# A change to a kernel

A Trainium2 kernel in Tile. Each change is traced through the code before it is run; then its result is given, and at the end why.

## The inputs

From the reference program:

~~~python
D_MODEL = 2048
BATCH = 1
SEQ = 256
DEPTH = 2
C_A = 512
H_B = 16
HEAD_DIM = 64
C_B = H_B * HEAD_DIM
C_C = 512
POOL_WINDOWS = (2, 4, 8, 16)
N_POOL_GROUPS = len(POOL_WINDOWS)
C_G = C_C // N_POOL_GROUPS
MIX_WIDTH = C_A + C_B + C_C
IN_WIDTH = 2 * C_A + 3 * C_B + C_C
CONV_WIDTH = 31
CONV_HALF = CONV_WIDTH // 2
DILATED_PATTERNS = ((128, 1), (512, 4), (2048, 16))
ATTN_BLOCK = 64
ROT_DIM = HEAD_DIM // 4
ROPE_THETA = 500000.0
FFN_HIDDEN = int(math.ceil((8 * D_MODEL / 3) / 256) * 256)
EPS = 1e-6
NEG = -1e30
kernel_name = "hybrid_conv_dilatedattn_pool_encoder"
_drawn_inputs = setup_inputs
def setup_inputs(seed: int = 0) -> dict:
    key = jax.random.key(seed)
    ks = jax.random.split(key, 20)
    f32 = jnp.float32
    def nrm(k, shape, scale):
        return jax.random.normal(k, shape, f32) * scale
    def gain(k, shape):
        return 1.0 + 0.05 * jax.random.normal(k, shape, f32)
    return {
        "x": jax.random.normal(ks[0], (BATCH, SEQ, D_MODEL), f32),
        "w_in": nrm(ks[1], (DEPTH, D_MODEL, IN_WIDTH), D_MODEL ** -0.5),
        "conv_w": nrm(ks[2], (DEPTH, CONV_WIDTH, C_A), CONV_WIDTH ** -0.5),
        "conv_b": nrm(ks[3], (DEPTH, C_A), 0.02),
        "conv_ln_g": gain(ks[4], (DEPTH, C_A)),
        "conv_ln_b": nrm(ks[5], (DEPTH, C_A), 0.02),
        "pool_w": nrm(ks[6], (DEPTH, N_POOL_GROUPS, C_G, C_G), C_G ** -0.5),
        "pool_scale": gain(ks[7], (DEPTH, C_C)),
        "g_mix": gain(ks[8], (DEPTH, MIX_WIDTH)),
        "w_out": nrm(ks[9], (DEPTH, MIX_WIDTH, D_MODEL), MIX_WIDTH ** -0.5),
        "g_pre_mix": gain(ks[10], (DEPTH, D_MODEL)),
        "g_post_mix": gain(ks[11], (DEPTH, D_MODEL)),
        "g_pre_ffn": gain(ks[12], (DEPTH, D_MODEL)),
        "g_post_ffn": gain(ks[13], (DEPTH, D_MODEL)),
        "w_gate": nrm(ks[14], (DEPTH, D_MODEL, FFN_HIDDEN), D_MODEL ** -0.5),
        "w_up": nrm(ks[15], (DEPTH, D_MODEL, FFN_HIDDEN), D_MODEL ** -0.5),
        "w_down": nrm(ks[16], (DEPTH, FFN_HIDDEN, D_MODEL), FFN_HIDDEN ** -0.5),
    }
def setup_inputs(seed=0):
    import zlib
    import numpy as np
    out = dict(_drawn_inputs(seed))
    spreads = {}
    factors = {'conv_ln_b': 4.083}
    for name, (base, spread) in spreads.items():
        noise = np.random.default_rng([zlib.crc32(name.encode()), seed]).standard_normal(out[name].shape)
        drawn = base * np.exp(spread * noise) if base else spread * noise
        out[name] = __import__('jax').numpy.asarray(drawn.astype(out[name].dtype))
    for name, factor in factors.items():
        out[name] = (out[name] * factor).astype(out[name].dtype)
    return out
~~~

## The kernel

This version passes the check below.

~~~python
from contextlib import ExitStack
import concourse.bass as bass
import concourse.tile as tile
from concourse import mybir
from concourse._compat import with_exitstack
F32 = mybir.dt.float32
F32R = mybir.dt.float32r
AF = mybir.ActivationFunctionType
ALU = mybir.AluOpType
AX = mybir.AxisListType
P = 128
S = 256
NT = S // P
D = 2048
KD = D // P
DEPTH = 2
C_A = 512
C_B = 1024
HALF_B = C_B // 2
HD = 64
ROT = 16
NHH = HALF_B // HD
FFN = 5632
CW = 31
CPAD = CW // 2
EPS = 1e-6
NB = 512
WIN_POOL = (2, 4, 8, 16)
LAG = 4
LEAD = 2
AHEAD = 3
RING = 8
RAW = 4
WARM = 2
@with_exitstack
def hybrid_encoder_kernel(
    ctx: ExitStack,
    tc: tile.TileContext,
    x, w_in, conv_w, conv_b, conv_ln_g, conv_ln_b, pool_w, pool_scale, g_mix,
    w_out, g_pre_mix, g_post_mix, g_pre_ffn, g_post_ffn, w_gate, w_up, w_down,
    c_ident, c_mask, c_rope, c_pool, out,
):
    nc = tc.nc
    ctx.enter_context(tc.manual_schedule())
    cst = ctx.enter_context(tc.tile_pool(name="cst", bufs=1))
    xp = ctx.enter_context(tc.tile_pool(name="xp", bufs=1))
    s4 = ctx.enter_context(tc.tile_pool(name="s4", bufs=23))
    s2 = ctx.enter_context(tc.tile_pool(name="s2", bufs=6))
    sm = ctx.enter_context(tc.tile_pool(name="sm", bufs=3))
    rawp = ctx.enter_context(tc.tile_pool(name="rawp", bufs=RAW))
    hlp = ctx.enter_context(tc.tile_pool(name="hlp", bufs=RING))
    acc0 = ctx.enter_context(tc.tile_pool(name="acc0", bufs=2, space=bass.MemoryType.PSUM))
    acc1 = ctx.enter_context(tc.tile_pool(name="acc1", bufs=2, space=bass.MemoryType.PSUM))
    trp = ctx.enter_context(tc.tile_pool(name="trp", bufs=2, space=bass.MemoryType.PSUM))
    scp = ctx.enter_context(tc.tile_pool(name="scp", bufs=1, space=bass.MemoryType.PSUM))
    pop = ctx.enter_context(tc.tile_pool(name="pop", bufs=1, space=bass.MemoryType.PSUM))
    accp = (acc0, acc1)
    class Job:
        def __init__(self, w, c0, kts, stat, done):
            self.w, self.c0, self.kts, self.stat, self.done = w, c0, kts, stat, done
            self.ps = [None, None]
    groups = []
    segments = []
    def add_jobs(jobs):
        for job in jobs:
            n = len(job.kts)
            for i in range(0, n, 2):
                groups.append((job, i))
    raw_t = {}
    hl_t = {}
    ptr = {"dma": 0, "prep": 0}
    def emit_dma(g):
        job, i = groups[g]
        k0 = job.kts[i][0]
        assert job.kts[i + 1][0] == k0 + 1
        t = rawp.tile([P, 2, NB], F32, tag="raw", name="raw")
        nc.sync.dma_start(
            t,
            job.w[k0 * P : (k0 + 2) * P, job.c0 : job.c0 + NB].rearrange(
                "(k p) n -> p k n", p=P
            ),
        )
        raw_t[g] = t
    def emit_prep(g):
        raw = raw_t.pop(g)
        hl = hlp.tile([P, 2, 2, NB], F32R, tag="hl", name="hl")
        if g == 0:
            nc.vector.tensor_copy(hl[:, 0], raw)
        else:
            nc.scalar.activation(hl[:, 0], raw, AF.Copy)
        hl_t[g] = hl
        lows.append((raw, hl))
    lows = []
    def flush_low():
        while lows:
            raw, hl = lows.pop(0)
            nc.vector.tensor_tensor(hl[:, 1], raw, hl[:, 0].bitcast(F32), ALU.subtract)
    def pump(limit, tail, low=True):
        pump_high(limit, tail)
        if low:
            flush_low()
    def pump_high(limit, tail):
        while ptr["prep"] < min(limit, len(groups)) and ptr["prep"] < tail + RING:
            while ptr["dma"] < min(ptr["prep"] + RAW, len(groups)):
                emit_dma(ptr["dma"])
                ptr["dma"] += 1
            emit_prep(ptr["prep"])
            ptr["prep"] += 1
    def emit_mm(g, t):
        job, i = groups[g]
        n = len(job.kts)
        if i == 0:
            job.ps[t] = accp[t].tile([P, NB], F32, tag=f"acc{t}", name=f"acc{t}")
        ps = job.ps[t]
        hl = hl_t[g]
        for j in range(2):
            xh, xl = job.stat(t, job.kts[i + j][1])
            first = i + j == 0
            last = i + j == n - 1
            nc.tensor.matmul(ps, xh, hl[:, 0, j], start=first, stop=False)
            nc.tensor.matmul(ps, xh, hl[:, 1, j], start=False, stop=False)
            nc.tensor.matmul(ps, xl, hl[:, 0, j], start=False, stop=last)
        if t == 1:
            hl_t.pop(g)
        if i + 2 >= n:
            job.ps[t] = None
            job.done(t, ps)
    tasks = []
    clock = {"step": 0}
    def spawn(gen, delay=0):
        tasks.append([clock["step"] + delay, gen])
    def run_tasks():
        i = 0
        while i < len(tasks):
            due, gen = tasks[i]
            if due <= clock["step"]:
                try:
                    w = next(gen)
                    tasks[i][0] = clock["step"] + (w or 1)
                except StopIteration:
                    tasks.pop(i)
                    continue
            i += 1
        clock["step"] += 1
    used = {}
    def tr_free():
        k = clock["step"]
        if used.get(k):
            return False
        used[k] = True
        return True
    def rsqrt_sum(ss, cols, name):
        part = None
        for c in range(cols - 1):
            new = sm.tile([P, 1], F32, tag="part", name="part")
            if part is None:
                nc.gpsimd.tensor_scalar(new, ss[:, c : c + 1], EPS, None, ALU.add)
            else:
                nc.gpsimd.tensor_scalar(new, ss[:, c : c + 1], part, None, ALU.add)
            part = new
        ms = sm.tile([P, 1], F32, tag="ms", name="ms")
        nc.gpsimd.tensor_scalar(
            ms, ss[:, cols - 1 : cols], EPS if part is None else part, None, ALU.add
        )
        rs = sm.tile([P, 1], F32, tag=name, name=name)
        nc.gpsimd.tensor_tensor(rs, ms, half_neg, ALU.pow)
        return rs
    def sumsq(dst, src, n):
        junk = sm.tile([P, NB], mybir.dt.bfloat16, tag="scratch", name="junk", bufs=1)
        nc.scalar.activation(junk, src, AF.Square, scale=n ** -0.5, accum_out=dst)
    def transpose4(srcs, dst, gcol):
        pst = trp.tile([P, 4, P], F32, tag="tr", name="tr")
        for j in range(4):
            nc.tensor.transpose(pst[:, j], srcs[j], ident)
        if gcol is None:
            nc.scalar.activation(dst[:, 0], pst, AF.Copy)
            nc.vector.tensor_tensor(dst[:, 1], pst, dst[:, 0].bitcast(F32), ALU.subtract)
        else:
            for j in range(4):
                g = gT[:, gcol + j : gcol + j + 1]
                nc.scalar.activation(dst[:, 0, j], pst[:, j], AF.Copy, scale=g)
            for j in range(4):
                g = gT[:, gcol + j : gcol + j + 1]
                nc.vector.scalar_tensor_tensor(
                    dst[:, 1, j], pst[:, j], g, dst[:, 0, j].bitcast(F32),
                    ALU.mult, ALU.subtract,
                )
    def blocks4(ap):
        return [ap[:, j * P : (j + 1) * P] for j in range(4)]
    def hl_tile(name):
        return s4.tile([P, 2, 4, P], F32R, tag="s4", name=name)
    def buf4(name, shape=(P, NT, NB)):
        return s4.tile(list(shape), F32, tag="s4", name=name)
    xT = {}
    yT = {}
    yB = {}
    fT = {}
    rs_in = {}
    def stat_of(store):
        def stat(t, k):
            tl = store[t, k // 4]
            return tl[:, 0, k % 4], tl[:, 1, k % 4]
        return stat
    def xT_first(t, b):
        d = hl_tile("xT")
        transpose4(blocks4(xt[t, b]), d, 4 * b)
        xT[t, b] = d
    outs = {}
    oss = {}
    gpost = {}
    def load_gain(src, l, dst):
        for h in range(2):
            g = s4.tile([P, 2, NB], F32, tag="s4", name="gain")
            nc.sync.dma_start(
                g, src[l, h * 1024 : (h + 1) * 1024].rearrange("(a n) -> a n", a=2)
                .partition_broadcast(P)
            )
            dst[h] = g
    def out_chunk_final(t, n):
        o = outs[n][:, t]
        if n == 0:
            oss[t] = sm.tile([P, 4], F32, tag=f"oss{t}", name="oss")
        sumsq(oss[t][:, n : n + 1], o, D)
        gain = gpost[n // 2][:, n % 2]
        if n < 2 + (t == 0):
            nc.gpsimd.tensor_tensor(o, o, gain, ALU.mult)
            scaled[t, n] = o
        elif n == 2:
            scaled[t, n] = o
        else:
            og = s2.tile([P, NB], F32, tag="s2", name="og")
            nc.vector.tensor_tensor(og, o, gain, ALU.mult)
            scaled[t, n] = og
    scaled = {}
    rs_post = {}
    def residual_scale(t):
        rs_post[t] = rsqrt_sum(oss[t], 4, f"rsp{t}")
    def late_gain():
        o = scaled[1, 2]
        nc.vector.tensor_tensor(o, o, gpost[1][:, 0], ALU.mult)
    def x_update(t, n):
        nc.vector.scalar_tensor_tensor(
            xt[t, n], scaled[t, n], rs_post[t], xt[t, n], ALU.mult, ALU.add
        )
    def x_store(t, n):
        nc.sync.dma_start(
            out[0, t * P : (t + 1) * P, n * NB : (n + 1) * NB], xt[t, n]
        )
    def xT_next(t, n, gcol):
        d = hl_tile("xT")
        transpose4(blocks4(xt[t, n]), d, gcol + 4 * n)
        xT[t, n] = d
    ssx = {}
    def pre_sumsq(t, ns):
        if 0 in ns:
            ssx[t] = sm.tile([P, 4], F32, tag="ssx", name="ssx")
        for n in ns:
            sumsq(ssx[t][:, n : n + 1], xt[t, n], D)
    def pre_scale(t):
        ss = ssx[t]
        rs_in[t] = rsqrt_sum(ss, 4, f"rsin{t}")
    def mixer_jobs(l):
        st = {}
        bc = {}
        def load_layer():
            st["base"] = clock["step"] - 8
            pq = s4.tile([P, 2, NB], F32, tag="s4", name="pq")
            psc = pq[:, 0]
            nc.sync.dma_start(psc, pool_scale[l].partition_broadcast(P))
            pw = pq[:, 1].rearrange("p (g d) -> p g d", g=4)
            nc.sync.dma_start(pw, pool_w[l].rearrange("g c d -> c g d"))
            bc.update(psc=psc, pw=pw, pm=[])
            yield 3
            for t in range(NT):
                m = s4.tile([P, 4, S], F32, tag="s4", name="pm")
                nc.sync.dma_start(m, c_pool[:, t * P : (t + 1) * P].rearrange("g p s -> p g s"))
                bc["pm"].append(m)
                yield 4
            yield 8
            lnp = s4.tile([P, 2, NB], F32, tag="s4", name="lnp")
            nc.sync.dma_start(lnp[:, 0], conv_ln_g[l].partition_broadcast(P))
            nc.sync.dma_start(lnp[:, 1], conv_ln_b[l].partition_broadcast(P))
            bc["lnp"] = lnp
        def gate_done(t, ps):
            if t == 0:
                st["sig"] = buf4("sig")
            nc.scalar.activation(st["sig"][:, t], ps, AF.Sigmoid, scale=rs_in[t])
        def a_done(t, ps):
            if t == 0:
                st["h"] = buf4("h")
                st["hT"] = buf4("hT", (P, 4, S))
            nc.vector.scalar_tensor_tensor(
                st["h"][:, t], ps, rs_in[t], st["sig"][:, t], ALU.mult, ALU.mult
            )
            spawn(a_transpose(t), 2)
        def a_transpose(t):
            pst = trp.tile([P, 4, P], F32, tag="tr", name="tr")
            for j in range(4):
                nc.tensor.transpose(pst[:, j], st["h"][:, t, j * P : (j + 1) * P], ident)
            nc.scalar.activation(
                st["hT"][:, :, t * P : (t + 1) * P], pst, AF.Copy
            )
            if t == NT - 1:
                spawn(conv_task(), 1)
            return
            yield
        def conv_task():
            acc = buf4("cacc", (P, 4, S))
            n = 0
            for k in [CPAD] + [k for k in range(CW) if k != CPAD]:
                lo, hi = max(0, CPAD - k), min(S, S + CPAD - k)
                for c in range(4):
                    w = cwT[:, c, l * CW + k : l * CW + k + 1]
                    src = st["hT"][:, c, lo + k - CPAD : hi + k - CPAD]
                    if k == CPAD:
                        b = gT[:, G_CB + l * 4 + c : G_CB + l * 4 + c + 1]
                        nc.vector.tensor_scalar(acc[:, c], src, w, b, ALU.mult, ALU.add)
                    else:
                        nc.vector.scalar_tensor_tensor(
                            acc[:, c, lo:hi], src, w, acc[:, c, lo:hi], ALU.mult, ALU.add
                        )
                    n += 1
                    if n % 7 in (0, 3):
                        yield
            yA = buf4("yA")
            st["yA"] = yA
            for t in range(NT):
                yield 2
                pst = trp.tile([P, 4, P], F32, tag="tr", name="tr")
                for c in range(4):
                    nc.tensor.transpose(pst[:, c], acc[:, c, t * P : (t + 1) * P], ident)
                yield
                bs = sm.tile([P, 6], F32, tag="bs", name="bs")
                nc.vector.bn_stats(bs, pst.rearrange("p a b -> p (a b)"))
                mv = sm.tile([P, 2], F32, tag="mv", name="mv")
                nc.vector.bn_aggr(mv, bs)
                ve = sm.tile([P, 1], F32, tag="ve", name="ve")
                nc.gpsimd.tensor_scalar(ve, mv[:, 1:2], EPS, None, ALU.add)
                rstd = sm.tile([P, 1], F32, tag="rstd", name="rstd")
                nc.gpsimd.tensor_tensor(rstd, ve, half_neg, ALU.pow)
                yield
                y = yA[:, t]
                nc.vector.tensor_scalar(
                    y, pst.rearrange("p a b -> p (a b)"), mv[:, 0:1], rstd,
                    ALU.subtract, ALU.mult,
                )
                nc.vector.tensor_tensor(y, y, bc["lnp"][:, 0], ALU.mult)
                nc.vector.tensor_tensor(y, y, bc["lnp"][:, 1], ALU.add)
            yield 1
            for t in range(NT):
                nc.scalar.activation(yA[:, t], yA[:, t], AF.Silu)
            for t in range(NT):
                y = yA[:, t]
                ss = sm.tile([P, 1], F32, tag="ssA", name="ssA")
                sumsq(ss, y, C_A)
                rs = rsqrt_sum(ss, 1, "rsA")
                yield
                nc.scalar.activation(y, y, AF.Copy, scale=rs)
                yield
                while not tr_free():
                    yield
                d = hl_tile("yTA")
                transpose4(blocks4(y), d, G_MX + l * KD)
                yT[t, 0] = d
        def pool_done(t, ps):
            if t == 0:
                st["u"] = buf4("u")
            nc.scalar.activation(st["u"][:, t], ps, AF.Copy, scale=rs_in[t])
            if t == NT - 1:
                spawn(pool_task(), 2)
        def pool_task():
            pT = buf4("pT", (P, 4, S))
            for hf in range(2):
                pst = trp.tile([P, 2, S], F32, tag="tr", name="tr")
                for gi in range(2):
                    g = 2 * hf + gi
                    for t in range(NT):
                        nc.tensor.matmul(
                            pst[:, gi], st["u"][:, t, g * P : (g + 1) * P],
                            bc["pm"][t][:, g], start=t == 0, stop=t == NT - 1,
                        )
                nc.scalar.activation(pT[:, 2 * hf : 2 * hf + 2], pst, AF.Copy)
                yield
            yC = buf4("yC")
            yield
            for t in range(NT):
                pst = trp.tile([P, 4, P], F32, tag="tr", name="tr")
                for g in range(4):
                    nc.tensor.matmul(
                        pst[:, g], pT[:, g, t * P : (t + 1) * P], bc["pw"][:, g],
                        start=True, stop=True,
                    )
                y = yC[:, t]
                nc.vector.tensor_tensor(
                    y, pst.rearrange("p a b -> p (a b)"), bc["psc"], ALU.mult
                )
                ss = sm.tile([P, 1], F32, tag="ssC", name="ssC")
                sumsq(ss, y, C_A)
                rs = rsqrt_sum(ss, 1, "rsC")
                yield 2
                nc.scalar.activation(y, y, AF.Copy, scale=rs)
                yield
            while clock["step"] < st["base"] + 62:
                yield
            for t in range(NT):
                while not tr_free():
                    yield
                d = hl_tile("yTC")
                transpose4(blocks4(yC[:, t]), d, G_MX + l * KD + 12)
                yT[t, 3] = d
                yield
        def qk_done(which, hf):
            def done(t, ps):
                if t == 0:
                    st[which, hf] = buf4(which)
                    st[which + "T", hf] = [
                        s4.tile([P, 4, S], F32R, tag="s4", name=which + "T") for _ in range(2)
                    ]
                z = st[which, hf][:, t]
                nc.scalar.activation(z, ps, AF.Copy, scale=rs_in[t])
                zr = z.rearrange("p (h e) -> p h e", e=HD)[:, :, :ROT]
                pr = ps.rearrange("p (h e) -> p h e", e=HD)[:, :, :ROT]
                tab = sm.tile([P, 2, NHH, ROT], F32, tag="scratch", name="rtmp", bufs=1)
                for c in range(2):
                    cb = rope[:, t, c].unsqueeze(1).to_broadcast([P, NHH, ROT])
                    nc.vector.scalar_tensor_tensor(
                        tab[:, c], pr, rs_in[t], cb, ALU.mult, ALU.mult
                    )
                hr = ROT // 2
                nc.vector.tensor_tensor(
                    zr[:, :, :hr], tab[:, 0, :, :hr], tab[:, 1, :, hr:], ALU.subtract
                )
                nc.vector.tensor_tensor(
                    zr[:, :, hr:], tab[:, 0, :, hr:], tab[:, 1, :, :hr], ALU.add
                )
                used[clock["step"] + 3] = True
                spawn(qk_transpose(which, hf, t), 3)
            return done
        def qk_transpose(which, hf, t):
            pst = trp.tile([P, 4, P], F32, tag="tr", name="tr")
            for j in range(4):
                nc.tensor.transpose(
                    pst[:, j], st[which, hf][:, t, j * P : (j + 1) * P], ident
                )
            hi, lo = (a[:, :, t * P : (t + 1) * P] for a in st[which + "T", hf])
            nc.scalar.activation(hi, pst, AF.Copy)
            nc.vector.tensor_tensor(lo, pst, hi.bitcast(F32), ALU.subtract)
            return
            yield
        def v_done(hf):
            def done(t, ps):
                if t == 0:
                    st["v", hf] = [
                        s4.tile([P, NHH, 2, HD], F32R, tag="s4", name="v") for _ in range(NT)
                    ]
                v = st["v", hf][t].rearrange("p (g e) c d -> p g e c d", e=2)
                pv = ps.rearrange("p (g e d) -> p g e d", e=2, d=HD)
                for e in range(2):
                    hi, lo = v[:, :, e, e], v[:, :, e, 1 - e]
                    nc.scalar.activation(hi, pv[:, :, e], AF.Copy, scale=rs_in[t])
                    nc.vector.scalar_tensor_tensor(
                        lo, pv[:, :, e], rs_in[t], hi.bitcast(F32), ALU.mult, ALU.subtract
                    )
            return done
        def head_task(hf, h):
            qT, kT, v = st["qT", hf], st["kT", hf], st["v", hf]
            pr, r0 = h // 2, (h % 2) * HD
            sc = scp.tile([P, NT, S], F32, tag="sc", name="sc")
            pt = s2.tile([P, NT, S], F32, tag="s2", name="pt")
            mx = sm.tile([P, NT], F32, tag="mx", name="mx")
            den = sm.tile([P, NT], F32, tag="den", name="den")
            for t in range(NT):
                for i, (a, b) in enumerate(((0, 0), (0, 1), (1, 0))):
                    nc.tensor.matmul(
                        sc[:, t], qT[a][r0 : r0 + HD, pr, t * P : (t + 1) * P],
                        kT[b][r0 : r0 + HD, pr], start=i == 0, stop=i == 2,
                    )
            for t in range(NT):
                nc.vector.tensor_tensor_reduce(
                    pt[:, t], sc[:, t], mask[:, (1 - t) * P : (1 - t) * P + S], 1.0, -3.0e38, ALU.add, ALU.max,
                    accum_out=mx[:, t : t + 1],
                )
            nmx = sm.tile([P, NT], F32, tag="nmx", name="nmx")
            nc.gpsimd.tensor_scalar(nmx, mx, -(HD ** -0.5), None, ALU.mult)
            yield
            for t in range(NT):
                nc.scalar.activation(
                    pt[:, t], pt[:, t], AF.Exp, bias=nmx[:, t : t + 1], scale=HD ** -0.5,
                    accum_out=den[:, t : t + 1],
                )
            yield
            rden = sm.tile([P, NT], F32, tag="rden", name="rden")
            nc.vector.reciprocal(rden, den)
            for t in range(NT):
                nc.vector.tensor_scalar(pt[:, t], pt[:, t], rden[:, t : t + 1], None, ALU.mult)
            yield 2
            while not tr_free():
                yield
            pst = trp.tile([P, NT, S], F32, tag="tr", name="tr")
            for kt in range(NT):
                for t in range(NT):
                    nc.tensor.transpose(
                        pst[:, kt, t * P : (t + 1) * P], pt[:, t, kt * P : (kt + 1) * P], ident
                    )
            pT = [s2.tile([P, NT, S], F32R, tag="s2", name="pT") for _ in range(2)]
            nc.scalar.activation(pT[0], pst, AF.Copy)
            nc.vector.tensor_tensor(pT[1], pst, pT[0].bitcast(F32), ALU.subtract)
            yield 2
            if h % 2 == 0:
                st["po", hf] = pop.tile([P, 2, S], F32, tag="po", name="po")
            po = st["po", hf]
            n = 0
            for kt in range(NT):
                vv = v[kt][:, h].rearrange("p c d -> p (c d)")
                for b in range(2):
                    nc.tensor.matmul(
                        po[:, h % 2], vv, pT[b][:, kt], start=n == 0, stop=n == 3,
                    )
                    n += 1
            e = h % 2
            r, r2 = slice(e * HD, (e + 1) * HD), slice((1 - e) * HD, (2 - e) * HD)
            if e == 0:
                st["yv", hf] = s2.tile([P, 2, S], F32, tag="s2", name="yv")
            yv = st["yv", hf]
            nc.scalar.activation(yv[r, 1], po[r2, e], AF.Copy)
            nc.vector.tensor_tensor(yv[r, 0], po[r, e], yv[r, 1], ALU.add)
            if h % 2 == 0:
                return
            if pr == 0:
                yB[hf] = [s4.tile([P, 4, S], F32R, tag="s4", name="yB") for _ in range(2)]
            hi, lo = yB[hf]
            col = G_MX + l * KD + 4 + 4 * hf + pr
            sq = sq_acc
            if (hf, pr) != (0, 0):
                sq = s2.tile([P, S], F32, tag="s2", name="sq")
            y, g = yv[:, 0], gT[:, col : col + 1]
            nc.scalar.activation(hi[:, pr], y, AF.Copy, scale=g)
            nc.scalar.activation(sq, y, AF.Square)
            nc.vector.scalar_tensor_tensor(
                lo[:, pr], y, g, hi[:, pr].bitcast(F32), ALU.mult, ALU.subtract
            )
            if sq is not sq_acc:
                nc.gpsimd.tensor_tensor(sq_acc, sq_acc, sq, ALU.add)
            if hf == 1 and pr == 3:
                yield 2
                ssb = scp.tile([P, NT], F32, tag="sc", name="ssb")
                for t in range(NT):
                    nc.tensor.matmul(
                        ssb[:, t : t + 1], sq_acc[:, t * P : (t + 1) * P], ones,
                        start=True, stop=True,
                    )
                ms = sm.tile([P, NT], F32, tag="msb", name="msb")
                nc.vector.tensor_scalar(ms, ssb, 1.0 / C_B, EPS, ALU.mult, ALU.add)
                rs = sm.tile([P, NT], F32, tag="rsb", name="rsb")
                nc.gpsimd.tensor_tensor(
                    rs, ms, half_neg.to_broadcast([P, NT]), ALU.pow
                )
                for t in range(NT):
                    rs_b[t] = rs[:, t : t + 1]
        rs_b = {}
        def attn_task(hf, pace):
            for h in range(NHH):
                spawn(head_task(hf, h))
                yield pace[h % len(pace)]
        def v_last(hf, pace):
            base = v_done(hf)
            def done(t, ps):
                base(t, ps)
                if t == NT - 1:
                    spawn(attn_task(hf, pace), 1)
            return done
        def k_last(hf, pace):
            base = qk_done("k", hf)
            def done(t, ps):
                base(t, ps)
                if t == NT - 1:
                    spawn(attn_task(hf, pace), 5)
            return done
        kin = [(k, k) for k in range(KD)]
        sx = stat_of(xT)
        q0, k0, v0, p0 = 1024, 2048, 3072, 4096
        wl = w_in[l]
        jobs = [
            Job(wl, C_A, kin, sx, gate_done),
            Job(wl, 0, kin, sx, a_done),
            Job(wl, p0, kin, sx, pool_done),
            Job(wl, q0, kin, sx, qk_done("q", 0)),
            Job(wl, k0, kin, sx, qk_done("k", 0)),
            Job(wl, v0, kin, sx, v_last(0, (2,))),
            Job(wl, q0 + HALF_B, kin, sx, qk_done("q", 1)),
            Job(wl, k0 + HALF_B, kin, sx, k_last(1, (1, 2))),
            Job(wl, v0 + HALF_B, kin, sx, v_done(1)),
        ]
        def sy(t, k):
            if 4 <= k < 12:
                hi, lo = (a[:, k % 4, t * P : (t + 1) * P] for a in yB[k // 4 - 1])
                return hi, lo
            tl = yT[t, k // 4]
            return tl[:, 0, k % 4], tl[:, 1, k % 4]
        def ac_done(n):
            def done(t, ps):
                if t == 0:
                    outs[n] = buf4("out")
                nc.scalar.activation(outs[n][:, t], ps, AF.Copy)
            return done
        def b_done(n):
            def done(t, ps):
                o = outs[n][:, t]
                nc.vector.scalar_tensor_tensor(o, ps, rs_b[t], o, ALU.mult, ALU.add)
                out_chunk_final(t, n)
            return done
        ac = [(k, k) for k in (12, 13, 14, 15, 0, 1, 2, 3)]
        bb = [(k, k) for k in range(4, 12)]
        for n in range(4):
            jobs.append(Job(w_out[l], n * NB, ac, sy, ac_done(n)))
        for n in range(4):
            jobs.append(Job(w_out[l], n * NB, bb, sy, b_done(n)))
        return jobs, load_layer
    def ffn_jobs(l):
        sx = stat_of(xT)
        kin = [(k, k) for k in range(KD)]
        sg = {}
        jobs = []
        parts = ((0, 1, 2, 3), (4, 5, 6, 7), (8, 9, 10))
        def gate_done(t, ps):
            sg[t] = s2.tile([P, NB], F32, tag="s2", name="sg")
            nc.scalar.activation(sg[t], ps, AF.Silu, scale=rs_in[t])
        def up_done(c):
            def done(t, ps):
                f = sg.pop(t)
                nc.vector.scalar_tensor_tensor(f, ps, rs_in[t], f, ALU.mult, ALU.mult)
                def tr():
                    d = hl_tile("fT")
                    transpose4(blocks4(f), d, None)
                    fT[t, c] = d
                    return
                    yield
                spawn(tr(), 1)
            return done
        def stat_f(c0):
            def stat(t, k):
                tl = fT[t, c0 + k // 4]
                return tl[:, 0, k % 4], tl[:, 1, k % 4]
            return stat
        def down_done(pi, n):
            def done(t, ps):
                if pi == 0 and t == 0:
                    outs[n] = buf4("out")
                o = outs[n][:, t]
                if pi == 0:
                    nc.scalar.activation(o, ps, AF.Copy)
                else:
                    nc.vector.tensor_tensor(o, ps, o, ALU.add)
                if pi == len(parts) - 1:
                    out_chunk_final(t, n)
            return done
        for pi, cs in enumerate(parts):
            for c in cs:
                jobs.append(Job(w_gate[l], c * NB, kin, sx, gate_done))
                jobs.append(Job(w_up[l], c * NB, kin, sx, up_done(c)))
            kts = [(cs[0] * 4 + k, k) for k in range(4 * len(cs))]
            for n in range(4):
                jobs.append(Job(w_down[l], n * NB, kts, stat_f(cs[0]), down_done(pi, n)))
        return jobs
    G_MX, G_CB = KD, KD + DEPTH * KD
    G_FF = G_CB + DEPTH * 4
    G_PM = G_FF + DEPTH * KD
    NG = G_PM + (DEPTH - 1) * KD
    seg_info = []
    for l in range(DEPTH):
        jobs, load_layer = mixer_jobs(l)
        a = len(groups)
        add_jobs(jobs)
        seg_info.append((a, len(groups), load_layer, (g_post_mix, l), G_FF + l * KD))
        a = len(groups)
        add_jobs(ffn_jobs(l))
        nxt = G_PM + l * KD if l + 1 < DEPTH else None
        seg_info.append((a, len(groups), None, (g_post_ffn, l), nxt))
    warm = s2.tile([P, NB], F32, tag="s2", name="warm")
    nc.vector.memset(warm, 0.0)
    one3 = cst.tile([P, 3], F32, name="one3")
    tbl, half_neg, ones = (one3[:, i : i + 1] for i in range(3))
    nc.gpsimd.memset(tbl, 0.0)
    nc.scalar.activation(tbl, tbl, AF.Sigmoid)
    wps = scp.tile([P, NB], F32, tag="sc", name="wps")
    for i in range(WARM):
        nc.tensor.matmul(wps, warm[:, :P], warm, start=True, stop=True)
    nc.gpsimd.memset(half_neg, -0.5)
    nc.gpsimd.memset(ones, 1.0)
    sq_acc = cst.tile([P, S], F32, name="sq_acc")
    xt = {}
    for t in range(NT):
        for n in range(4):
            xt[t, n] = xp.tile([P, NB], F32, tag=f"x{t}{n}", name=f"x{t}{n}")
    def load_x(t, n):
        nc.sync.dma_start(
            xt[t, n], x[0, t * P : (t + 1) * P, n * NB : (n + 1) * NB]
        )
    ident = cst.tile([P, P], F32, name="ident")
    g0row = s2.tile([P, P], F32, tag="s2", name="g0row")
    nc.sync.dma_start(ident, c_ident)
    nc.scalar.dma_start(g0row[:KD], g_pre_mix[0].rearrange("(k p) -> k p", p=P))
    for n in range(4):
        for t in range(NT):
            load_x(t, n)
            g = 2 * n + t
            if g < RAW:
                emit_dma(g)
    ptr["dma"] = RAW
    gT = cst.tile([P, NG], F32, name="gT")
    cwT = cst.tile([P, 4, DEPTH * CW], F32, name="cwT")
    mask = cst.tile([P, 3 * P], F32, name="mask")
    rope = cst.tile([P, NT, 2, ROT], F32, name="rope")
    def setup_gains():
        pst = trp.tile([P, 4, P], F32, tag="tr", name="tr")
        nc.tensor.transpose(pst[:, 0, :KD], g0row[:KD], ident[:KD, :KD])
        nc.vector.tensor_copy(gT[:, :KD], pst[:, 0, :KD])
    rows = {}
    def load_setup():
        grow = s2.tile([P, P], F32, tag="s2", name="grow")
        cwrow = s2.tile([P, C_A], F32, tag="s2", name="cwrow")
        nc.sync.dma_start(grow[: DEPTH * KD], g_mix.rearrange("l (k p) -> (l k) p", p=P))
        nc.sync.dma_start(
            grow[DEPTH * KD : DEPTH * (KD + 4)], conv_b.rearrange("l (k p) -> (l k) p", p=P)
        )
        r = DEPTH * (KD + 4)
        nc.sync.dma_start(
            grow[r : r + DEPTH * KD], g_pre_ffn.rearrange("l (k p) -> (l k) p", p=P)
        )
        r += DEPTH * KD
        nc.sync.dma_start(
            grow[r : NG - KD], g_pre_mix[1:].rearrange("l (k p) -> (l k) p", p=P)
        )
        nc.sync.dma_start(cwrow[: DEPTH * CW], conv_w.rearrange("l k c -> (l k) c"))
        nc.sync.dma_start(rope, c_rope.rearrange("(t p) c r -> p t c r", p=P))
        nc.sync.dma_start(mask, c_mask)
        rows.update(grow=grow, cwrow=cwrow)
    def setup_rest():
        grow = rows["grow"]
        m = NG - KD
        pst = trp.tile([P, 4, P], F32, tag="tr", name="tr")
        nc.tensor.transpose(pst[:, 0, :m], grow[:m], ident[:m, :m])
        nc.vector.tensor_copy(gT[:, KD:NG], pst[:, 0, :m])
    def setup_conv():
        cwrow = rows["cwrow"]
        pst = trp.tile([P, 4, P], F32, tag="tr", name="tr")
        n = DEPTH * CW
        for c in range(4):
            nc.tensor.transpose(pst[:, c, :n], cwrow[:n, c * P : (c + 1) * P], ident[:n, :n])
        nc.vector.tensor_copy(cwT, pst[:, :, :n])
    setup_gains()
    def trailing(s, n, first_seg):
        if s >= n:
            return s - LEAD - LAG
        if s >= n - LEAD:
            return n - LEAD - LAG - 1
        if first_seg:
            return s - (1 if s < 12 else LAG)
        return s - LAG
    col = None
    for si, (g0, g1, load_layer, post, pre) in enumerate(seg_info):
        n = g1 - g0
        first_seg = si == 0
        last_seg = si == len(seg_info) - 1
        p1 = g0
        end = n + LEAD + LAG
        if first_seg:
            pump(g0 + 1, g0)
            xT_first(0, 0)
            xT_first(1, 0)
            pump(g0 + 2, g0)
        for s in range(end):
            t0 = g0 + s
            t1 = g0 + trailing(s, n, first_seg)
            if 7 <= s < n - 1:
                pump(t0 + 1 + AHEAD, p1)
            if s == n - 22:
                load_gain(*post, gpost)
            if not last_seg:
                if s == end - 1:
                    pump(g1 + 5, p1, low=False)
            if not first_seg and s in (3, 5, 7, 9):
                xT_next(1, (s - 3) // 2, col)
            if s < n:
                emit_mm(t0, 0)
            if s == n - 1:
                residual_scale(0)
            while p1 < g1 and p1 <= t1:
                emit_mm(p1, 1)
                p1 += 1
            if not last_seg and s == n + 2:
                xT_next(0, 0, pre)
                xT_next(0, 1, pre)
            if last_seg:
                if s == n - 1:
                    for c in range(4):
                        x_update(0, c)
                        x_store(0, c)
                if s == end - 1:
                    late_gain()
                    residual_scale(1)
                    for c in range(4):
                        x_update(1, c)
                        x_store(1, c)
            else:
                if s == n - 1:
                    pump(g1 + 2, p1)
                    x_update(0, 0)
                    x_update(0, 1)
                if s == n:
                    x_update(0, 2)
                    nc.scalar.activation(tbl, tbl, AF.Sigmoid if si % 2 else AF.Silu)
                    pump(g1 + 3, p1)
                if s == n + 1:
                    x_update(0, 3)
                if s == n + 2:
                    pump(g1 + 4, p1)
                if s == end - 1:
                    residual_scale(1)
            if first_seg:
                if s < 6:
                    xT_first(s % 2, s // 2 + 1)
                    pump(t0 + 3, p1)
                if s == 6:
                    pump(t0 + 4, p1)
                if s == 1:
                    load_setup()
                if s == 8:
                    setup_rest()
                if s == 10:
                    setup_conv()
                if s == 6:
                    pre_sumsq(0, range(4))
                    pre_scale(0)
                if s == 7:
                    pre_sumsq(1, range(4))
                    pre_scale(1)
            else:
                if s == 0:
                    flush_low()
                    x_update(1, 0)
                if s in (0, 2):
                    xT_next(0, 2 + s // 2, col)
                if s == 5:
                    late_gain()
                if s in (4, 6, 8):
                    x_update(1, s // 2 - 1)
                if s < 7:
                    pump(t0 + 1 + AHEAD, p1)
                if s < 4:
                    pre_sumsq(0, (s,))
                if s == 3:
                    pre_scale(0)
                if s in (5, 6, 8, 9):
                    pre_sumsq(1, (s - 5 - s // 8,))
                if s == 9:
                    pre_scale(1)
            if load_layer is not None and s == 8:
                spawn(load_layer())
            run_tasks()
        col = pre
    assert not tasks
_INS = ["x", "w_in", "conv_w", "conv_b", "conv_ln_g", "conv_ln_b", "pool_w", "pool_scale",
        "g_mix", "w_out", "g_pre_mix", "g_post_mix", "g_pre_ffn", "g_post_ffn", "w_gate",
        "w_up", "w_down"]
_OUTS = [((1, 256, 2048), "float32")]
def _constants():
    import numpy as np
    ident = np.eye(P, dtype=np.float32)
    pos = np.arange(S)
    d = np.arange(-P, S)[None, :] - np.arange(P)[:, None]
    cnt = (np.abs(d) <= 64).astype(np.int64) + (d % 4 == 0) + (d % 16 == 0)
    mask = np.where(cnt > 0, 8.0 * np.log(np.maximum(cnt, 1)), -1e30).astype(np.float32)
    half = ROT // 2
    inv = np.float32(500000.0) ** (-np.arange(0, ROT, 2, dtype=np.float32) / np.float32(ROT))
    ang = (pos.astype(np.float32)[:, None] * inv.astype(np.float32)[None, :]).astype(np.float32)
    rope = np.zeros((S, 2, ROT), np.float32)
    for i, f in enumerate((np.cos, np.sin)):
        rope[:, i, :half] = f(ang)
        rope[:, i, half:] = f(ang)
    pool = np.zeros((4, S, S), np.float32)
    for g, win in enumerate(WIN_POOL):
        for q in range(S):
            lo, hi = max(q - win // 2, 0), min(q + win - win // 2, S)
            pool[g, lo:hi, q] = 1.0 / (hi - lo)
            pool[g, q, q] -= 1.0
    return {"c_ident": ident, "c_mask": mask, "c_rope": rope, "c_pool": pool}
def kernel(**inputs):
    import numpy as _np
    import concourse.bacc as _bacc
    import concourse.tile as _tile
    from concourse import mybir as _mybir
    from concourse.bass_utils import run_bass_kernel_spmd as _run
    nc = _bacc.Bacc("TRN2", target_bir_lowering=False, num_devices=1)
    arrays, args = {}, []
    feeds = [(name, inputs[name]) for name in _INS] + list(_constants().items())
    for name, value in feeds:
        a = _np.ascontiguousarray(value)
        arrays[f"in_{name}_dram"] = a
        args.append(nc.dram_tensor(f"in_{name}_dram", a.shape, _mybir.dt.from_np(a.dtype), kind="ExternalInput").ap())
    for i, (shape, dtype) in enumerate(_OUTS):
        dt = _mybir.dt.from_np(_np.dtype(dtype))
        args.append(nc.dram_tensor(f"out_{i}_dram", shape, dt, kind="ExternalOutput").ap())
    with _tile.TileContext(nc) as tc:
        hybrid_encoder_kernel(tc, *args)
    r = _run(nc, [arrays], core_ids=[0])
    return r.results[0]["out_0_dram"]
~~~

## The check

Each version is built for the chip and then run in the instruction-level simulator with its race detector on. The run must end, and the outputs must be finite and agree with the reference within bounds. A version can fail by a data race, a semaphore race, a deadlock, NaN or inf, wrong values, a read of memory that it has not written, or a refusal by the build. The simulator fills memory that was never written with NaN and refuses most reads of bytes that still belong to an earlier tile. Tile gives a tile its slot at its first write; tiles of one tag take their slots in the order in which the code first writes them, while other ready work may be reordered; a deadlock over slots is found when the kernel is built.

## Change 1, to the kernel above

~~~diff
--- before.py
+++ after.py
@@ -31,7 +31,7 @@
 AHEAD = 3
 RING = 8
 RAW = 4
-WARM = 2
+WARM = 3
 @with_exitstack
 def hybrid_encoder_kernel(
     ctx: ExitStack,
@@ -159,17 +159,19 @@
                 nc.gpsimd.tensor_scalar(new, ss[:, c : c + 1], part, None, ALU.add)
             part = new
         ms = sm.tile([P, 1], F32, tag="ms", name="ms")
-        nc.gpsimd.tensor_scalar(
-            ms, ss[:, cols - 1 : cols], EPS if part is None else part, None, ALU.add
-        )
+        last = ss[:, cols - 1 : cols]
+        if part is None:
+            nc.gpsimd.tensor_scalar(ms, last, EPS, None, ALU.add)
+        else:
+            nc.scalar.activation(ms, last, AF.Identity, bias=part)
         rs = sm.tile([P, 1], F32, tag=name, name=name)
         nc.gpsimd.tensor_tensor(rs, ms, half_neg, ALU.pow)
         return rs
     def sumsq(dst, src, n):
         junk = sm.tile([P, NB], mybir.dt.bfloat16, tag="scratch", name="junk", bufs=1)
         nc.scalar.activation(junk, src, AF.Square, scale=n ** -0.5, accum_out=dst)
-    def transpose4(srcs, dst, gcol):
-        pst = trp.tile([P, 4, P], F32, tag="tr", name="tr")
+    def transpose4(srcs, dst, gcol, pool=trp, tag="tr"):
+        pst = pool.tile([P, 4, P], F32, tag=tag, name="tr")
         for j in range(4):
             nc.tensor.transpose(pst[:, j], srcs[j], ident)
         if gcol is None:
@@ -248,7 +250,8 @@
         )
     def xT_next(t, n, gcol):
         d = hl_tile("xT")
-        transpose4(blocks4(xt[t, n]), d, gcol + 4 * n)
+        where = {(1, 0): (scp, "sc"), (1, 1): (pop, "po")}.get((t, n), (trp, "tr"))
+        transpose4(blocks4(xt[t, n]), d, gcol + 4 * n, *where)
         xT[t, n] = d
     ssx = {}
     def pre_sumsq(t, ns):
@@ -463,6 +466,7 @@
                     )
             return done
         def head_task(hf, h):
+            gap = 2 - hf
             qT, kT, v = st["qT", hf], st["kT", hf], st["v", hf]
             pr, r0 = h // 2, (h % 2) * HD
             sc = scp.tile([P, NT, S], F32, tag="sc", name="sc")
@@ -493,7 +497,7 @@
             nc.vector.reciprocal(rden, den)
             for t in range(NT):
                 nc.vector.tensor_scalar(pt[:, t], pt[:, t], rden[:, t : t + 1], None, ALU.mult)
-            yield 2
+            yield gap
             while not tr_free():
                 yield
             pst = trp.tile([P, NT, S], F32, tag="tr", name="tr")
@@ -505,34 +509,36 @@
             pT = [s2.tile([P, NT, S], F32R, tag="s2", name="pT") for _ in range(2)]
             nc.scalar.activation(pT[0], pst, AF.Copy)
             nc.vector.tensor_tensor(pT[1], pst, pT[0].bitcast(F32), ALU.subtract)
-            yield 2
+            yield gap
             if h % 2 == 0:
                 st["po", hf] = pop.tile([P, 2, S], F32, tag="po", name="po")
-            po = st["po", hf]
+            po = st["po", hf][:, h % 2]
             n = 0
             for kt in range(NT):
                 vv = v[kt][:, h].rearrange("p c d -> p (c d)")
                 for b in range(2):
                     nc.tensor.matmul(
-                        po[:, h % 2], vv, pT[b][:, kt], start=n == 0, stop=n == 3,
+                        po, vv, pT[b][:, kt], start=n == 0, stop=n == 3,
                     )
                     n += 1
+            yield
             e = h % 2
             r, r2 = slice(e * HD, (e + 1) * HD), slice((1 - e) * HD, (2 - e) * HD)
             if e == 0:
-                st["yv", hf] = s2.tile([P, 2, S], F32, tag="s2", name="yv")
+                st["yv", hf] = pt
             yv = st["yv", hf]
-            nc.scalar.activation(yv[r, 1], po[r2, e], AF.Copy)
-            nc.vector.tensor_tensor(yv[r, 0], po[r, e], yv[r, 1], ALU.add)
+            nc.scalar.activation(yv[r, 1], po[r2], AF.Copy)
+            nc.vector.tensor_tensor(yv[r, 0], po[r], yv[r, 1], ALU.add)
             if h % 2 == 0:
                 return
+            yield
             if pr == 0:
                 yB[hf] = [s4.tile([P, 4, S], F32R, tag="s4", name="yB") for _ in range(2)]
             hi, lo = yB[hf]
             col = G_MX + l * KD + 4 + 4 * hf + pr
             sq = sq_acc
             if (hf, pr) != (0, 0):
-                sq = s2.tile([P, S], F32, tag="s2", name="sq")
+                sq = yv[:, 1]
             y, g = yv[:, 0], gT[:, col : col + 1]
             nc.scalar.activation(hi[:, pr], y, AF.Copy, scale=g)
             nc.scalar.activation(sq, y, AF.Square)
@@ -542,7 +548,7 @@
             if sq is not sq_acc:
                 nc.gpsimd.tensor_tensor(sq_acc, sq_acc, sq, ALU.add)
             if hf == 1 and pr == 3:
-                yield 2
+                yield
                 ssb = scp.tile([P, NT], F32, tag="sc", name="ssb")
                 for t in range(NT):
                     nc.tensor.matmul(
@@ -574,7 +580,7 @@
             def done(t, ps):
                 base(t, ps)
                 if t == NT - 1:
-                    spawn(attn_task(hf, pace), 5)
+                    spawn(attn_task(hf, pace), 4)
             return done
         kin = [(k, k) for k in range(KD)]
         sx = stat_of(xT)
@@ -767,7 +773,6 @@
         if first_seg:
             pump(g0 + 1, g0)
             xT_first(0, 0)
-            xT_first(1, 0)
             pump(g0 + 2, g0)
         for s in range(end):
             t0 = g0 + s
@@ -818,6 +823,8 @@
                 if s == end - 1:
                     residual_scale(1)
             if first_seg:
+                if s == 0:
+                    xT_first(1, 0)
                 if s < 6:
                     xT_first(s % 2, s // 2 + 1)
                     pump(t0 + 3, p1)
@@ -841,10 +848,10 @@
                     x_update(1, 0)
                 if s in (0, 2):
                     xT_next(0, 2 + s // 2, col)
-                if s == 5:
+                if s == 4:
                     late_gain()
-                if s in (4, 6, 8):
-                    x_update(1, s // 2 - 1)
+                if s in (3, 5, 7):
+                    x_update(1, s // 2)
                 if s < 7:
                     pump(t0 + 1 + AHEAD, p1)
                 if s < 4:
~~~

### Trace

1. The diff, in order.
 - `WARM` 2→3: one more matmul into `wps` (tag "sc").
 - `rsqrt_sum`: the last add moves from gpsimd to ScalarE, `AF.Identity` with `bias=part`, when `cols` > 1.
 - `transpose4`, `xT_next`: pool and tag become arguments; (1,0) goes to scp "sc", (1,1) to pop "po".
 - `head_task`: `gap = 2 - hf` replaces two `yield 2`; `po` becomes a slice; a `yield` now stands between the po matmuls and their evacuation; `yv` becomes the even head's `pt`; another `yield` precedes the odd tail; `sq` becomes `yv[:, 1]`; the yield before `ssb` shrinks to 1.
 - `k_last`: delay 5→4.
 - First segment: `xT_first(1, 0)` moves to the bottom of s=0.
 - Later segments: `late_gain` at s=4, `x_update(1, 1..3)` at s=3,5,7.

2. Warm matmul: each has `start=True, stop=True` into the same tile; nobody reads it. `warm` is memset before. Closed.

3. `rsqrt_sum` with `cols=4`: `part` is [P,1] fp32 in SBUF, `ms` is [P,1], and ScalarE computes func(scale*in+bias), so ms = ss[3]+part, the same sum. The Trainium skill gives ScalarE [128,1] pointer operands for bias. `part` is written by gpsimd earlier in the same call. Closed.

4. `xT_next` banks: [P,4,P] fp32 is 2048 bytes, one bank, as `sc` and `po` tiles are. PSUM total stays 2+2+2+1+1 = 8 banks. These run at s=3 and s=5 of later segments, outside attention; the mixer's attention has drained by then and `rs_b` has been consumed by `b_done`. Closed.

5. `x_update` order. The top of the loop runs `xT_next(1, n)` at s=3,5,7,9; updates are n=0 at s=0, n=1 at 3, n=2 at 5, n=3 at 7, all at the bottom of an earlier step. `late_gain` (s=4) precedes update 2 (s=5). `pre_sumsq(1, ...)` takes n=0,1,2,3 at 5,6,8,9. Closed by those indices.

6. `xT_first(1, 0)` at s=0: `trailing` gives s-1 below 12, so the first t=1 matmul is at s=1. It is written before. The order of "tr" and "s4" tiles is unchanged. Closed.

7. `k_last` with delay 4. Job 7 (k1) has groups 56..63: t=0 ends at step 63, t=1 at 67. The attention task is due at 71. Does `st["v", hf]` exist then? Job 8 has groups 64..71; its t=0 `done` runs in `emit_mm` at step 71, before `run_tasks`. Head 0 starts at 71, exp 72, normalise 73, transpose 74, po 75; v t=1 is done at 75 in `emit_mm`, again before `run_tasks`. Both reads are covered, exactly.

8. `po` has `bufs=1`. Is the previous pair's `po` evacuated, in code order, before the next even head writes a new one? Within one half: hf=0 transposes at X, po at X+2, evacuation at X+3. The next head's X is at least one later by `tr_free`, so its po comes no earlier than that evacuation's step, and the older task stands first in the list. Closed inside a half. The boundary hf=0 → hf=1, where the gap changes from 2 to 1, is left.

9. Transpose steps of hf=0. `v_last(0)`: group 47, t=1 at 51, so heads start at 52,54,...,66 and ask from start+4. Steps marked by `qk_done`: q1 t=0 55→58, t=1 59→62; k1 63→66, 67→70. The pool task waits for base+62 (base = 8-8 = 0): 62 is marked, so it takes 63 and 64. Conv: starts at 22, 124 operations with 18+17 = 35 yields, so 57; transposes at 59 and 63; Silu at 66; scale 67; `tr_free` at 68, then 70 is marked, so 71. Pool and conv precede the heads in `tasks`. The heads get: h0 56, h1 59, h2 60, h3 65, h4 67, h5 69, h6 72, h7 73.

10. So h7 of hf=0: transposes at 73, po matmuls at 75, then the new `yield`, evacuation at 76. h6: po at 74, evacuation at 75. Head 0 of hf=1: X=74 (73 is taken by h7 and 74 is free), po at 75. In step 75 the list runs h6's evacuation, h7's matmuls into the old tile, then head 0's `pop.tile(...)` and its matmuls into the new tile. The reads `nc.scalar.activation(yv[r, 1], po[r2], AF.Copy)` and the vector add of h7 are issued in step 76, after it. Before the change h7 evacuated in its matmul step (75), and head 0 wrote po at 78.

11. Does a later-issued release make a real cycle? PE stops at head 0's first po matmul until h7's ScalarE copy and vector add have read the only slot. Head 1 of hf=1 starts at 72 and transposes at 75, later in the same step: its PE transposes stand behind head 0's matmuls, and `nc.scalar.activation(pT[0], pst, AF.Copy)` waits for them. That copy stands before h7's evacuation on ScalarE, whose queue is strict FIFO by the Trainium skill's PSUM page; VectorE has the matching `pT[1]` subtract ahead of h7's add. PE waits for ScalarE, ScalarE for PE: a cycle under `manual_schedule` order. Reordering h7's evacuation ahead would break it, and no printed line asks for that.

12. s2 slots (6). At 72: pt4 (held until h5's tail at 73), pt6, pt7, hf=1 h0's pt, h6's two pT make 6, and head 1's pt is a seventh. Is that already fatal? pt7 ends with h7's PE transposes at 73, which need only earlier work, so a slot can come free without the stalled VectorE. Not counted as certain. The earlier code also reached seven at step 66 (yv in place of pt2), so a wait on later-issued work alone need not fail; the cycle in step 11 is what matters.

13. Values in `yv = pt`: pt's transposes precede the first write; the halves r of both planes are written by the even and odd heads, and y is read afterwards. `sq = yv[:, 1]` is written after the adds consumed it, and gpsimd reads SBUF only. `po` head 1's `start` comes after head 0's group is finished and evacuated in code order. Closed.

14. Weighing: shapes, values and moved updates hold. The forecast is a slot deadlock on "po" at the hand-over from hf=0 to hf=1 in layer 0, around step 75, found at the build. What remains uncertain is only whether the builder would move h7's evacuation earlier.

Verdict before the run: it deadlocks (chance of passing: 10 in 100).

### Result

The version deadlocked.

~~~text
DeadlockException: Deadlock detected!
Tile pT_2084 (needed by I-2086, InstTensorTensor from kernel.py::511) is waiting for a slot of tag 's2' of pool 's2' (bufs=6); all of that tag's slots are held by pT_2083, pt_1605, pt_1768, pt_1843, pt_1955, pt_2037.
Tile raw_2134 (needed by I-2135, InstDMACopy from kernel.py::77) is waiting for a slot of tag 'raw' (without tag= or offset=, a tile's tag is its name) of pool 'rawp' (bufs=4); all of that tag's slots are held by raw_1968, raw_1999, raw_2050, raw_2089.
Tile po_2156 (needed by I-2157, InstMatmult from kernel.py::520) is waiting for a slot of tag 'po' (without tag= or offset=, a tile's tag is its name) of pool 'pop' (bufs=1); all of that tag's slots are held by po_1826.
If the tiles on a line above must be live at the same time, raise bufs= for their tag or give some of them another tag.
  line 911, in kernel: with _tile.TileContext(nc) as tc:
~~~

## Trying a fix

Step 12 dismissed the real shortage; step 11 blamed a later handover. Counted steps likely place pT_2084 in head 4 of hf=0, step 67. Of six s2 slots, pT_2083 is its first pT; pt_1605, pt_1768, pt_1843, pt_1955 and pt_2037 fit heads 2, 4, 5, 6, 7. Head 3's matmuls are at 67 too, but the two added yields put its evacuation at 68 and its tail at 69. Head 2's pt, now `yv`, stays held until that tail. VectorE waits at head 4's subtract with head 3's add queued behind it, so `po_2156` also waits for `po_1826`, and the `raw` line follows. Head 3 must finish with `yv` before head 4's pT. More bufs would cost scarce SBUF; making both yields conditional on hf=1 keeps the split there and the reuse of pt everywhere.

~~~diff
--- before.py
+++ after.py
@@ -522,5 +522,6 @@
                     )
                     n += 1
-            yield
+            if hf:
+                yield
             e = h % 2
             r, r2 = slice(e * HD, (e + 1) * HD), slice((1 - e) * HD, (2 - e) * HD)
@@ -532,5 +533,6 @@
             if h % 2 == 0:
                 return
-            yield
+            if hf:
+                yield
             if pr == 0:
                 yB[hf] = [s4.tile([P, 4, S], F32R, tag="s4", name="yB") for _ in range(2)]
~~~

At step 67 head 3 now ends before head 4 transposes: four pt and two pT fill six slots. Steps 73 and 74 ask for a seventh, but PE frees pT tiles with the po matmuls of heads 6 and 7, which need nothing stalled. Half 1 peaks at six, and its first po follows head 7's evacuation. The last `ssb` lands at 88, ahead of `b_done` at 91. The remaining risk is a miscounted step at the handover. Chance of passing: 84 in 100.

The patched version passed the check.

The pass shows that the deadlock needs half 0's extra steps before evacuation and tail; the step numbers remain a count, and the version was not run on a chip. By the same count, step 74 asks for an eighth s2 tile as well as a seventh: half 1's head 2 takes its `pt` there. Head 7's po matmuls at 75 free two slots, so that wait ends too. The patch cures the fault. It gives up half 0's split between po matmuls, evacuation and tail, and keeps half 1's. No run tested either conditional yield alone. Spacing half 0's heads wider through `v_last(0, (2,))` is another place, untested.

## Why change 1 failed

A slot wait ends only if the last access that frees a slot neither stands behind the waiting instruction on its engine nor depends on work that does. This comes from `manual_schedule` order together with allocation at first write.

`st["yv", hf] = pt` carries an even head's tile on to the odd head's tail. With both yields in half 0, that tail follows the next head's `pT` writes, whose VectorE subtract waits for the tile.

Before the change, the odd head finished inside its matmul step, ahead of that subtract.

On a chip. The build stops while the instructions are being ordered, so no program exists and nothing reaches a chip.

The trace in hindsight. The outcome was reached by a wrong cause. Step 11 decided it, with a "po" cycle between the halves; the blocked tiles are likely head 4's, inside half 0.

Step 14 is false in "slot deadlock on "po" at the hand-over from hf=0 to hf=1 in layer 0, around step 75": the wait that cannot end is for "s2", likely at step 67. A seventh tile already asks at step 66, head 7's `pt`, but head 3's po matmuls at 67 free its slot. Step 12 counted s2 only at 72 and at the earlier code's 66, so the seven of step 67 were missed, not dismissed, although step 9 had the right transposes, 65 and 67. Its closing clause, "the cycle in step 11 is what matters", is false for this build, which reports a wait on "s2".

The hand-over cycle was not put to the test. In the patched version half 0's head 7 evacuates at 75, inside its matmul step, and stands before half 1's head 0 in that step's list, so the overlap is gone.

To carry over. When a change reuses a tile under a later role or adds yields before its last use, recount that tag's live tiles at every step where a new one is first written. Where they exceed `bufs`, check that the release neither is queued behind the instruction that waits for it nor depends on work that is.
